# A change to a kernel

A Trainium2 kernel in Tile. Each change is traced through the code before it is run; then its result is given, and at the end why.

## The inputs

From the reference program:

~~~python
D_MODEL = 1024
BATCH = 1
SEQ = 256
DEPTH = 2
N_MIXERS = 2
N_ATTN_LAYERS = (DEPTH + 1) // 2
N_SSD_LAYERS = DEPTH // 2
MEM_LEN = 256
EPS = 1e-6
DA_HEAD_DIM = 64
DA_N_HEADS = D_MODEL // (2 * DA_HEAD_DIM)
DA_QK_WIDTH = DA_N_HEADS * 2 * DA_HEAD_DIM
DA_V_WIDTH = DA_N_HEADS * 2 * DA_HEAD_DIM
DA_IN_WIDTH = 2 * DA_QK_WIDTH + DA_V_WIDTH
Q_BLOCK = 128
ROPE_THETA = 10000.0
SSD_EXPAND = 2
SSD_D_INNER = SSD_EXPAND * D_MODEL
SSD_HEAD_DIM = 64
SSD_N_HEADS = SSD_D_INNER // SSD_HEAD_DIM
SSD_N_GROUPS = 8
SSD_HEADS_PER_GROUP = SSD_N_HEADS // SSD_N_GROUPS
SSD_D_STATE = 128
SSD_CONV_WIDTH = 4
SSD_CONV_DIM = SSD_D_INNER + 2 * SSD_N_GROUPS * SSD_D_STATE
SSD_IN_WIDTH = SSD_D_INNER + SSD_CONV_DIM + SSD_N_HEADS
SSD_CHUNK = 128
XA_N_HEADS = 4
XA_HEAD_DIM = D_MODEL // XA_N_HEADS
FFN_HIDDEN = 2816
kernel_name = "hybrid_diffattn_mamba2_macaron_memxattn"
~~~

The reference program's inputs, by name, type and shape:

~~~text
x: float32 [1, 256, 1024]
mem: float32 [1, 256, 1024]
positions: int32 [1, 256]
ffn1_norm: float32 [2, 1024]
ffn1_w_gate: float32 [2, 1024, 2816]
ffn1_w_up: float32 [2, 1024, 2816]
ffn1_w_down: float32 [2, 2816, 1024]
mix_norm: float32 [2, 1024]
da_w_in: float32 [1, 1024, 3072]
da_lambda_q1: float32 [1, 64]
da_lambda_k1: float32 [1, 64]
da_lambda_q2: float32 [1, 64]
da_lambda_k2: float32 [1, 64]
da_subln: float32 [1, 128]
da_w_out: float32 [1, 1024, 1024]
ssd_w_in: float32 [1, 1024, 6176]
ssd_conv_w: float32 [1, 4, 4096]
ssd_conv_b: float32 [1, 4096]
ssd_dt_bias: float32 [1, 32]
ssd_A_log: float32 [1, 32]
ssd_D: float32 [1, 32]
ssd_gnorm: float32 [1, 2048]
ssd_w_out: float32 [1, 2048, 1024]
xa_norm: float32 [2, 1024]
xa_mem_norm: float32 [2, 1024]
xa_w_q: float32 [2, 1024, 1024]
xa_w_kv: float32 [2, 1024, 2048]
xa_w_o: float32 [2, 1024, 1024]
ffn2_norm: float32 [2, 1024]
ffn2_w_gate: float32 [2, 1024, 2816]
ffn2_w_up: float32 [2, 1024, 2816]
ffn2_w_down: float32 [2, 2816, 1024]
final_norm: float32 [1024]
~~~

## The kernel

This version passes the check below. Parts that the changes do not touch are left out, as marked.

~~~python
from contextlib import ExitStack
import concourse.bass as bass
import concourse.tile as tile
from concourse import mybir
from concourse._compat import with_exitstack
F32 = mybir.dt.float32
F32R = mybir.dt.float32r
BF16 = mybir.dt.bfloat16
I32 = mybir.dt.int32
AF = mybir.ActivationFunctionType
ALU = mybir.AluOpType
AX = mybir.AxisListType
# ... lines 13 to 42 left out
def trunk(ctx, tc, a, out):
# ... lines 44 to 69 left out
    load_x(0)
    warm = slot("warm")
    nc.vector.memset(warm, 0.0)
    cst = const.tile([P, C_W - P], F32, name="cst")
    triu = cst[:, C_TRIU - P:C_TRIU]
    neghalf = const.tile([P, 16], F32, name="neghalf")
    nc.gpsimd.memset(neghalf, -0.5)
    class Pipe:
        def __init__(self):
            self.t = 0.0
            self.q = []
        def after(self, us, f):
            self.q.append((self.t + us, f))
        def pe(self, us):
            self.t += us
            while True:
                due = [e for e in self.q if e[0] <= self.t]
                if not due:
                    return
                self.run(min(due, key=lambda e: e[0]))
        def when(self, us, cond, f):
            self.after(us, lambda: f() if cond() else self.when(0.6, cond, f))
        def run(self, e):
            self.q.remove(e)
            e[1]()
        def need(self, lst, i):
            while i >= len(lst) or lst[i] is None:
                e = min(self.q, key=lambda e: e[0])
                self.t = max(self.t, e[0])
                self.run(e)
            return lst[i]
    pipe = Pipe()
    units = []
    written = []
    class W:
        def __init__(self, src, k0, nk, c0, n):
            self.src, self.k0, self.nk, self.c0, self.n = src, k0, nk, c0, n
            self.t = None
        def load(self, k=None, nk=None):
            if k is None:
                if self.t is not None:
                    return
                k, nk = 0, self.nk
            if self.t is None:
                t = wp.tile([P, 2048], F32, name="w", tag="w")
                self.t = t[:, :self.nk * self.n].rearrange("p (k c) -> p k c", c=self.n)
            r0 = (self.k0 + k) * P
            nc.sync.dma_start(self.t[:, k:k + nk, :], self.src[r0:r0 + nk * P, self.c0:self.c0 + self.n]
                              .rearrange("(k p) c -> p k c", p=P))
    class Pair:
        def __init__(self, parts, k0):
            self.parts, self.k0 = parts, k0
            self.t = None
        def load(self):
            if self.t is not None:
                return
            self.t = wp.tile([P, 2048], F32, name="w", tag="w").rearrange("p (k c) -> p k c", c=512)
            o = 0
            for src, c0, n in self.parts:
                nc.sync.dma_start(self.t[:, :, o:o + n], src[self.k0 * P:(self.k0 + 4) * P, c0:c0 + n]
                                  .rearrange("(k p) c -> p k c", p=P))
                o += n
    class Sum:
        def __init__(self, l, r, into=None):
            self.l, self.r, self.into, self.k0 = l, r, into, 0
            self.t = None
        def load(self):
            if self.t is not None:
                return
            self.l.load()
            if self.into is None:
                self.r.load()
                self.t = wp.tile([P, 2048], F32, name="w", tag="w").rearrange("p (k c) -> p k c", c=512)
            else:
                self.t = self.l.t
            w = self.r
            if self.into == "dma":
                for k in (0, 2):
                    r0 = (w.k0 + k) * P
                    nc.gpsimd.dma_start(self.t[:, k:k + 2, :], w.src[r0:r0 + 2 * P, w.c0:w.c0 + w.n]
# ... lines 150 to 156 stand in the diff
            self.hi = None
        def split(self):
            if self.hi is not None:
                return
            hi = hp.tile([P, 1024], F32R, name="whi", tag="hi")
            lo = hp.tile([P, 1024], F32R, name="wlo", tag="lo")
            ncol = sum(n for _, _, n in self.parts)
            self.hi, self.lo = (t[:, :self.nk * ncol].rearrange("p (k c) -> p k c", c=ncol) for t in (hi, lo))
            o = 0
            for w, c0, n in self.parts:
                w.load()
                src = w.t[:, self.k0 - w.k0:self.k0 - w.k0 + self.nk, c0:c0 + n]
                hv = self.hi[:, :, o:o + n]
                nc.scalar.copy(hv, src)
                self.eng.tensor_tensor(self.lo[:, :, o:o + n], src, hv.bitcast(F32), op=ALU.subtract)
                o += n
    grans = []
    done = [0]
    def ready(n):
        while done[0] < min(len(grans), n):
            grans[done[0]].split()
            done[0] += 1
    def use(gr):
        for g in gr:
            ready(g.at + AHEAD + 1)
            yield g
    def run_units():
        for gs, _ in units:
            for g in gs:
                g.at = len(grans)
                grans.append(g)
        E = mybir.EngineType
        with tc.manual_schedule(engines={E.PE, E.DVE, E.Activation, E.SP}):
            begin(first_norm)
            for gs, f in units[:2]:
                f(*gs)
        for gs, f in units[2:written[0]]:
            f(*gs)
        with tc.manual_schedule(engines={E.PE}):
            for gs, f in units[written[0]:written[1]]:
                f(*gs)
        for gs, f in units[written[1]:]:
            f(*gs)
    def mm3(o, lh, ll, rh, rl, start, stop, onto=False):
        nc.tensor.matmul(o, lhsT=lh, rhs=rh, start=start, stop=False, skip_group_check=onto)
        nc.tensor.matmul(o, lhsT=lh, rhs=rl, start=False, stop=False, skip_group_check=onto)
        nc.tensor.matmul(o, lhsT=ll, rhs=rh, start=False, stop=stop, skip_group_check=onto)
    def proj(kind, src, c0, ncol, norm, name, fins, eng=None):
        nk = 2048 // ncol
        ws = [W(src, k, nk, c0, ncol) for k in range(0, KT, nk)]
        for i, fin in enumerate(fins):
            def run(*gr, fin=fin):
                ps = v2(acc(name))
                for g in use(gr):
                    for k in range(g.nk):
                        kt = g.k0 + k
                        xh, xl = pipe.need(norm.x, kt)
                        for j in range(2):
                            js = slice(j * P, (j + 1) * P)
                            flags = (kt == 0 and j == 0, kt == KT - 1 and j == 1)
                            if kind == "a":
                                mm3(ps[:, j, :], g.hi[:, k, js], g.lo[:, k, js], xh, xl, *flags)
                            else:
                                mm3(ps[:, j, :], xh[:, js], xl[:, js], g.hi[:, k, :], g.lo[:, k, :], *flags)
                        pipe.pe(0.72)
                fin(ps)
            units.append(([Gran(k, 4, (ws[k // nk], 256 * i, 256), eng=eng if k and not i else None) for k in (0, 4)], run))
    def columns(src, c0, norm, name, fins):
        ws = [W(src, k, 4, c0, 512) for k in (0, 4)]
        out = []
        for i, fin in enumerate(fins):
            box = []
            for k0 in (0, 4):
                def step(g, fin=fin, box=box):
                    if not box:
                        box.append(v2(acc(name)))
                    for k in range(g.nk):
                        kt = g.k0 + k
                        xh, xl = pipe.need(norm.x, kt)
                        for j in range(2):
                            js = slice(j * P, (j + 1) * P)
                            mm3(box[0][:, j, :], g.hi[:, k, js], g.lo[:, k, js], xh, xl,
                                kt == 0 and j == 0, kt == KT - 1 and j == 1)
                        pipe.pe(0.72)
                    if g.k0:
                        fin(box[0])
                out.append((Gran(k0, 4, (ws[k0 // 4], 256 * i, 256)), step))
        return out
    def wide(parts, norm, name, fin, eng=None, single=False):
        ws = [[W(src, k, 4, c0, n) for k in range(0, KT, 4)] for src, c0, n in parts]
        def run(*gr):
            ps = [acc(name) for _ in range(2)]
            for g in use(gr):
                for k in range(g.nk):
                    kt = g.k0 + k
                    xh, xl = pipe.need(norm.x, kt)
                    if single and kt < 4:
                        for i, (l, r) in enumerate(((xh, g.hi), (xl, g.hi), (xh, g.lo))):
                            for t in range(2):
                                nc.tensor.matmul(ps[t], lhsT=l[:, t * P:(t + 1) * P], rhs=r[:, k, :],
                                                 start=kt == 0 and i == 0, stop=False)
                        pipe.pe(1.36)
                        continue
                    for t in range(2):
                        ts = slice(t * P, (t + 1) * P)
                        mm3(ps[t], xh[:, ts], xl[:, ts], g.hi[:, k, :], g.lo[:, k, :], kt == 0, kt == KT - 1)
                        pipe.pe(0.68)
            fin(ps)
        cut = [(k, 1) for k in range(KT)] if single else ((0, 2), (2, 2), (4, 2), (6, 2))
        units.append(([Gran(k, nk, *((w[k // 4], 0, n) for w, (_, _, n) in zip(ws, parts)),
                            eng=eng if k in ((3, 5) if single else (6,)) else None) for k, nk in cut], run))
    def stream(parts, norm, name, fin):
        ws = [Pair(parts, k) for k in range(0, KT, 4)]
        ps = []
        def step(g):
            if not ps:
                ps.extend(acc(name) for _ in range(2))
            for k in range(g.nk):
                kt = g.k0 + k
                xh, xl = pipe.need(norm.x, kt)
                for t in range(2):
                    ts = slice(t * P, (t + 1) * P)
                    mm3(ps[t], xh[:, ts], xl[:, ts], g.hi[:, k, :], g.lo[:, k, :], kt == 0, kt == KT - 1)
                    pipe.pe(0.68)
            if kt == KT - 1:
# ... lines 282 to 294 stand in the diff
        def s(i):
            return lambda k: tuple(v[:, k * P:(k + 1) * P] for v in pipe.need(mix, i))
        plan = [(x1, s(0)), (b11, a(0, 0)), (b22, s(1)), (x2, s(2)), (b21, a(0, 1)), (x3, s(3)), (x4, a(1, 1))]
        out = []
        for i in order:
            w, lhs = plan[i]
            for k0 in (0, 2):
                def step(g, i=i, lhs=lhs, k0=k0):
                    if not k0:
                        banks[i] = banks[ONTO[i]] if i in ONTO else acc("seven")
                    for k in range(k0, k0 + 2):
                        lh, ll = lhs(k)
                        mm3(banks[i], lh, ll, g.hi[:, k - k0, :], g.lo[:, k - k0, :], k == 0 and i < 2, k == 3, onto=i in ONTO)
                        pipe.pe(0.68)
                    if k0:
                        for w in {0: (x2, x3), 3: (x4,)}.get(i, ()):
                            w.load()
                        after(i, banks)
                out.append((Gran(w.k0 + k0, 2, (w, 0, 512)), step))
        return out
    def share(hosts, s, counts):
        out, hosts = [], list(hosts)
        for i, n in enumerate(counts):
            out += hosts[:n] + s[2 * i:2 * i + 2]
            hosts = hosts[n:]
        return out + hosts
    def weave(steps):
        def run(*gr):
            for g, (_, f) in zip(use(gr), steps):
                f(g)
        units.append(([g for g, _ in steps], run))
    def down(src, half, ks, lhs, banks, first, last):
        def step(g):
            if not banks:
                banks.extend(acc("out") for _ in range(2))
            for k in range(g.nk):
                kt = g.k0 + k
                for t in range(2):
                    xh, xl = pipe.need(lhs, kt)
                    ts = slice(t * P, (t + 1) * P)
                    mm3(banks[t], xh[:, ts], xl[:, ts], g.hi[:, k, :], g.lo[:, k, :], kt == first, kt == end)
                    pipe.pe(0.68)
                if kt == end:
                    last(half, banks)
        end = ks[-1][0] + ks[-1][1] - 1 if last else -1
        return [(Gran(k, 2, (w, 0, 512)), step) for w in [W(src, k0, nk, half * 512, 512) for k0, nk in ks]
                for k in range(w.k0, w.k0 + w.nk, 2)]
    def out_b(src, nkt, lhs, fin, order, hooks={}):
        banks = [[], []]
        first, last = order[0], order[-1] + 3
        def run(*gr, half):
            if not banks[half]:
                banks[half] += [acc("out") for _ in range(2)]
            for g in use(gr):
                for k in range(g.nk):
                    kt = g.k0 + k
                    for t in range(2):
                        xh, xl = pipe.need(lhs, kt)
                        ts = slice(t * P, (t + 1) * P)
                        mm3(banks[half][t], xh[:, ts], xl[:, ts], g.hi[:, k, :], g.lo[:, k, :], kt == first, kt == last)
                        pipe.pe(0.68)
                    if kt == last:
                        fin(half, banks[half])
        for half, k0 in [(c, k) for k in order for c in range(2)]:
            if (half, k0) in hooks:
                units.append(([], hooks[half, k0]))
            w = W(src, k0, 4, half * 512, 512)
            for k in range(k0, k0 + 4, 2):
                units.append(([Gran(k, 2, (w, 0, 512))], lambda *gr, half=half: run(*gr, half=half)))
    def split_act(dst_hi, dst_lo, src, scale):
        if not isinstance(src, (list, tuple)):
            dst_hi, dst_lo, src, scale = [dst_hi], [dst_lo], [src], [scale]
        for h_, s_, c_ in zip(dst_hi, src, scale):
            nc.scalar.activation(h_, s_, AF.Copy, scale=c_)
        for h_, l_, s_, c_ in zip(dst_hi, dst_lo, src, scale):
            nc.vector.scalar_tensor_tensor(l_, s_, c_, h_.bitcast(F32), op0=ALU.mult, op1=ALU.subtract)
    def rpow(src, scale, n, name, eps=EPS):
        m = sm.tile([P, 16], F32, name="msq", tag="msq")
        nc.vector.tensor_scalar(m[:, :n], src, scale, eps, op0=ALU.mult, op1=ALU.add)
        c = sm.tile([P, 16], F32, name=name, tag=name)
        nc.gpsimd.tensor_tensor(c[:, :n], m[:, :n], neghalf[:, :n], op=ALU.pow)
        return c
    def combine(y, out, waits, pre=()):
# ... lines 378 to 380 left out
        def mix(i, l, r, op):
# ... lines 382 to 391 left out
        steps = [*pre, lambda: mix(0, part(1, 0), part(1, 1), ALU.subtract), lambda: cut(0),
                 lambda: mix(2, 0, part(0, 0), ALU.subtract), lambda: mix(1, 2, part(0, 1), ALU.add), lambda: cut(1),
                 lambda: cut(2), lambda: mix(3, part(0, 0), part(1, 0), ALU.subtract), lambda: cut(3)]
        for f, w in zip(steps, waits):
            pipe.after(w, f)
    class Norm:
# ... lines 398 to 407 left out
        def square(self, c):
# ... lines 409 to 412 left out
            if self.n == 2:
                s = sm.tile([P, 16], F32, name="nsum", tag="nsum")
                nc.vector.tensor_tensor(s[:, 0:2], self.ss[:, 0:2], self.ss[:, 2:4], op=ALU.add)
# ... lines 416 to 431 left out
        def put(self, k, *pss):
# ... lines 433 to 435 left out
            if self.mixes:
                if units and self is not first_norm:
# ... lines 438 to 443 left out
        def blocks(self):
# ... lines 445 to 448 left out
            def full(p):
                for j in range(2):
                    xh, xl = self.x[2 * p + j]
                    nc.vector.tensor_tensor(v2(self.y[p])[:, j, :], xh.bitcast(F32), xl.bitcast(F32), op=ALU.add)
# ... lines 453 to 457 left out
        def add(self, c):
# ... lines 459 to 465 left out
    def upd(scale, norm):
        def fin(c, ps):
            for t in range(2):
                if scale == 1.0:
                    nc.vector.tensor_tensor(h[t][c], ps[t], h[t][c], op=ALU.add)
                else:
                    nc.vector.scalar_tensor_tensor(h[t][c], ps[t], scale, h[t][c], op0=ALU.mult, op1=ALU.add)
            norm.add(c)
        return fin
    cols0 = const.tile([P, KT + 1], F32, name="cols0")
    def begin(norm):
# ... lines 477 to 506 left out
        def second():
# ... lines 508 to 512 left out
        pipe.after(2.7, second)
# ... lines 514 to 516 left out
    first_norm = nrm = Norm(cols0, mixes=True)
# ... lines 518 to 560 left out
    def mem_prep():
# ... lines 562 to 566 left out
        nc.vector.tensor_tensor(mss[:, 4:6], mss[:, 0:2], mss[:, 2:4], op=ALU.add)
        nc.vector.tensor_scalar(mcol[:, 2:4], mss[:, 4:6], 1.0 / D, EPS, op0=ALU.mult, op1=ALU.add)
# ... lines 569 to 586 left out
    def lam_col():
# ... lines 588 to 590 left out
        nc.vector.tensor_reduce(lam[:, 0:2], pr, axis=AX.X, op=ALU.add)
# ... lines 592 to 597 left out
    def rope_tables():
# ... lines 599 to 610 left out
        for step in (2.0 ** 19, 2.0 ** 7, 2.0 ** -5):
            big = 1.5 * 2.0 ** 23 * step
            part = work("part", S)
            v.tensor_scalar(part, rest, big, big, op0=ALU.add, op1=ALU.subtract)
# ... lines 615 to 621 left out
            v.tensor_scalar(k, f, 12582912.0, 12582912.0, op0=ALU.add, op1=ALU.subtract)
            v.tensor_tensor(f, f, k, op=ALU.subtract)
            v.scalar_tensor_tensor(f, part, c2, f, op0=ALU.mult, op1=ALU.add)
            if first:
                v.scalar_tensor_tensor(tot, part, c3, f, op0=ALU.mult, op1=ALU.add)
                first = False
            else:
                v.scalar_tensor_tensor(f, part, c3, f, op0=ALU.mult, op1=ALU.add)
                v.tensor_tensor(tot, tot, f, op=ALU.add)
        v.scalar_tensor_tensor(tot, rest, 1.0 / TWO_PI, tot, op0=ALU.mult, op1=ALU.add)
        k = work("whole2", S)
        v.tensor_scalar(k, tot, 12582912.0, 12582912.0, op0=ALU.add, op1=ALU.subtract)
        v.tensor_tensor(tot, tot, k, op=ALU.subtract)
        neg = work("neg", S)
        v.scalar_tensor_tensor(neg, tot, -1.0, tot, op0=ALU.mult, op1=ALU.max)
        v.tensor_scalar(neg, neg, -1.0, 0.25, op0=ALU.mult, op1=ALU.add)
        v.tensor_scalar(tot, tot, TWO_PI, 3.1415925, op0=ALU.mult, op1=ALU.min)
        v.tensor_scalar(tot, tot, -3.1415925, None, op0=ALU.max)
        nc.scalar.activation(cos.rearrange("p t f -> p (t f)"), neg, AF.Sin, scale=TWO_PI)
        nc.scalar.activation(sin.rearrange("p t f -> p (t f)"), tot, AF.Sin)
    def ffn_hidden(nm, l, norm, fin, tail, extra=None):
        hid = [None] * NHT
        box = {}
        def gated(c, ps, n):
            def run():
                box[c] = [work("gs") for _ in range(2)]
                for t in range(2):
                    nc.scalar.activation(box[c][t][:, :n], ps[t][:, :n], AF.Silu, scale=norm.col[:, t:t + 1])
            return run
        def gate_fin(c):
            def fin(ps):
                if c == 0:
                    pipe.after(T["gate"], gated(c, ps, 512))
                else:
                    gated(c, ps, 512)()
            return fin
        def up_fin(c, o=0, n=512):
            def fin(ps):
                if o:
                    gated(c, ps, n)()
                us = box.pop(c)
                for t in range(2):
                    nc.vector.scalar_tensor_tensor(us[t][:, :n], ps[t][:, o:o + n], norm.col[:, t:t + 1], us[t][:, :n],
                                                   op0=ALU.mult, op1=ALU.mult)
                pipe.after(T["hid"], lambda: turn(c, us, n))
                extras(c)
            return fin
        def extras(c):
            for i in (2 * c, 2 * c + 1):
                if extra and i in extra:
                    extra[i]()
        def seven_fin(c):
            us, t = {}, {}
            def after(i, b):
                v = nc.vector
                def copy():
                    t[i] = work(f"p{i}")
                    nc.scalar.copy(t[i], b[i])
                def c12():
                    us[0] = t[3]
                    v.tensor_tensor(us[0], b[2], t[3], op=ALU.subtract)
                    nc.scalar.copy(b[2], t[1])
                    nc.scalar.activation(us[0], us[0], AF.Silu, scale=norm.col[:, 0:1])
                def c22():
                    us[1] = t[0]
                    v.tensor_tensor(t[0], t[0], b[5], op=ALU.subtract)
                    nc.scalar.activation(t[0], t[0], AF.Silu, scale=norm.col[:, 1:2])
                    if c == 4:
                        extras(6)
                def up(r):
                    v.scalar_tensor_tensor(us[r], b[i], norm.col[:, r:r + 1], us[r], op0=ALU.mult, op1=ALU.mult)
                    if r:
                        pipe.after(T["hid"], lambda: turn(c, [us[0], us[1]], 512))
                        extras(c)
                pipe.after(0.7, {0: copy, 1: copy, 3: copy, 2: c12, 5: c22, 4: lambda: up(0), 6: lambda: up(1)}[i])
            return after
        def turn(c, us, n):
            for i in range(0, n // P, 2):
                tp = v2(small_ps("htp"))
                for j in range(2):
                    for t in range(2):
                        nc.tensor.transpose(tp[:, j, t * P:(t + 1) * P], us[t][:, (i + j) * P:(i + j + 1) * P], ident)
                hi = v2(slot("hid_hi", F32R))
                lo = v2(slot("hid_lo", F32R))
                nc.scalar.copy(hi, tp)
                nc.vector.tensor_tensor(lo, tp, hi.bitcast(F32), op=ALU.subtract)
                for j in range(2):
                    hid[4 * c + i + j] = (hi[:, j, :], lo[:, j, :])
        wg, wu = a[nm + "_w_gate"][l], a[nm + "_w_up"][l]
        wide([(wg, 0, 512)], norm, "gate", gate_fin(0), **({} if units else dict(single=True, eng=nc.gpsimd)))
        c = HID // 512
        half = stream([(wg, c * 512, 256), (wu, c * 512, 256)], norm, "gateup", up_fin(c, 256, 256))
        five, six = [0, 1, 1, 1, 1, 0, 1], [1, 1, 1, 1, 1, 0, 1]
# ... lines 715 to 721 stand in the diff
        wd = a[nm + "_w_down"][l]
        def part(half, ps):
            def go():
                for t in range(2):
                    nc.vector.scalar_tensor_tensor(h[t][half], ps[t], 0.5, h[t][half], op0=ALU.mult, op1=ALU.add)
            pipe.after(0.7, go)
        d0 = down(wd, 0, [(0, 4), (20, 2), (4, 4), (8, 4), (12, 4), (16, 4)], hid, [], 0, fin)
        d1 = down(wd, 1, [(0, 4), (20, 2), (4, 4), (8, 4)], hid, [], 0, part)
        for i, j in ((0, 2), (2, 3), (3, 5), (5, 7)):
# ... lines 731 to 737 stand in the diff
        tail = tail(hid, wd)
        weave(steps + d0[7:9] + tail[:1] + d0[9:] + tail[1:])
    def ffn(nm, l, norm, nxt, extra=None):
        fin = upd(0.5, nxt)
        ffn_hidden(nm, l, norm, fin, lambda hid, wd: down(wd, 1, [(12, 4), (16, 4)], hid, [], 12, fin), extra)
    def diff_attention(norm, nxt, kv):
        w_in = a["da_w_in"][0]
        tab = {}
        qk = {}
        ats = {}
        ot = [None] * 8
        held = []
        def tables():
            t = const.tile([P, 6, 32], F32, name="cossinr")
            for i in range(2):
                nc.vector.tensor_scalar(t[:, i, :], cos[:, i, :], norm.col[:, i:i + 1], None, op0=ALU.mult)
                nc.vector.tensor_scalar(t[:, 2 + i, :], sin[:, i, :], norm.col[:, i:i + 1], None, op0=ALU.mult)
            nc.vector.tensor_scalar(t[:, 4:6, :], t[:, 2:4, :], -1.0, None, op0=ALU.mult)
            tab["t"] = t
        def rope(ps, key):
            b4 = [P, 8, 2, 32]
            r = "p (h x f) -> p h x f"
            rot = []
            for t in range(2):
                c, s, n = (tab["t"][:, i + t, :] for i in (0, 2, 4))
                x = ps[t].rearrange(r, x=2, f=32)
                t1, t2 = slot("rt1"), slot("rt2")
                nc.vector.tensor_tensor(t1.rearrange(r, x=2, f=32), x, c.unsqueeze(1).unsqueeze(1).broadcast_to(b4), op=ALU.mult)
                o = t2.rearrange(r, x=2, f=32)
                b3 = [P, 8, 32]
                nc.vector.tensor_tensor(o[:, :, 0, :], x[:, :, 1, :], n.unsqueeze(1).broadcast_to(b3), op=ALU.mult)
                nc.vector.tensor_tensor(o[:, :, 1, :], x[:, :, 0, :], s.unsqueeze(1).broadcast_to(b3), op=ALU.mult)
                nc.gpsimd.tensor_tensor(t1, t1, t2, op=ALU.add)
                rot.append(t1)
            def turn():
                for i in range(2):
                    tp = v2(small_ps("qkt"))
                    for j in range(2):
                        for t in range(2):
                            f = (2 * i + j) * P
                            nc.tensor.transpose(tp[:, j, t * P:(t + 1) * P], rot[t][:, f:f + P], ident)
                    q = v2(slot("qk"))
                    nc.scalar.copy(q, tp)
                    qk[key[0], 2 * key[1] + i] = q
                if key[0] == "k":
                    for i in range(4):
                        pipe.after(T["probs"][i], lambda i=i: probs(2 * key[1] + i // 2, i % 2))
            pipe.after(T["rot"], turn)
        def proj_fin(key):
            def fin(ps):
                if key == ("k", 1):
                    kv.fetch()
                if not tab:
                    def late():
                        tables()
                        rope(ps, key)
                    pipe.after(T["gate"], late)
                    return
                rope(ps, key)
            return fin
        def probs(c, j):
            q, k = qk["q", c], qk["k", c]
            st = sm.tile([P, 16], F32, name="st", tag="st")
            ps = []
            sc = [acc("sc") for _ in range(2)]
            rows = [slice(64 * b, 64 * b + 64) for b in range(2)]
            for b, r in enumerate(rows):
                nc.tensor.matmul(sc[b][:, 0:128], lhsT=q[r, j, 0:128], rhs=k[r, j, 0:128], start=True, stop=False)
            for b, r in enumerate(rows):
                nc.tensor.matmul(sc[b][:, 128:384], lhsT=q[r, j, 128:256], rhs=k[r, j, :], start=False, stop=False)
            for b in range(2):
                nc.tensor.matmul(sc[b].rearrange("p (i k) -> p i k", k=P)[:, 0:3:2, :], lhsT=id_bf, rhs=mask_bf,
                                 start=False, stop=True)
            for b in range(2):
                s = sc[b]
                nc.vector.tensor_reduce(st[:, 2 * b:2 * b + 1], s[:, 0:128], axis=AX.X, op=ALU.max, negate=True)
                nc.vector.tensor_reduce(st[:, 2 * b + 1:2 * b + 2], s[:, 128:384], axis=AX.X, op=ALU.max, negate=True)
                nc.vector.tensor_scalar(st[:, 4 + 2 * b:6 + 2 * b], st[:, 2 * b:2 * b + 2], 0.125, None, op0=ALU.mult)
                p = work("p", 384)
                nc.scalar.activation(p[:, 0:128], s[:, 0:128], AF.Exp, scale=0.125,
# ... lines 818 to 823 left out
            for qb, sl in ((0, slice(0, 128)), (1, slice(128, 384))):
                nc.vector.tensor_scalar(ps[0][:, sl], ps[0][:, sl], st[:, 12 + qb:13 + qb], None, op0=ALU.mult)
                nc.vector.scalar_tensor_tensor(ps[0][:, sl], ps[1][:, sl], st[:, 14 + qb:15 + qb], ps[0][:, sl],
                                               op0=ALU.mult, op1=ALU.add)
# ... lines 828 to 878 left out
        out_b(a["da_w_out"][0], KT, ot, upd(1.0, nxt), (0, 4), {(0, 0): kv.fetch, (0, 4): kv.mix})
# ... lines 880 to 885 left out
    class MemKV:
# ... lines 887 to 897 left out
        def mix(self):
# ... lines 899 to 931 left out
    def cross_attention(l, norm, kv, nxt):
# ... lines 933 to 1009 left out
        weave(share(q, seven((wkv, 1024), (wkv, 1536), kv.x, kv.s, mv_fin()), [2, 1, 1, 2, 1, 1, 0]))
        out_b(a["xa_w_o"][l], KT, ot, upd(1.0, nxt), (4, 0))
    def ssd(norm, nxt, kv):
# ... lines 1013 to 1048 left out
        def dt_steps(pd):
# ... lines 1050 to 1054 left out
            for t in range(2):
                v.tensor_tensor(xd[:, t, :], pd[t], dtb, op=ALU.add)
            v.scalar_tensor_tensor(u, xd, -1.0, xd, op0=ALU.mult, op1=ALU.min)
            tc.keep_in_program_order(nc.scalar.activation(nega, alog, AF.Exp))
            def second():
                nc.scalar.activation(u, u, AF.Exp)
                pipe.after(1.0, third)
            def third():
                v.tensor_scalar(s, u, 2.0, None, op0=ALU.add)
# ... lines 1064 to 1067 left out
                for c in (15, 13, 11, 9, 7, 5, 3):
                    v.scalar_tensor_tensor(dt, dt, 2.0 / c, s2, op0=ALU.add, op1=ALU.mult)
                v.scalar_tensor_tensor(dt, dt, 2.0, s, op0=ALU.add, op1=ALU.mult)
                v.scalar_tensor_tensor(dt, xd, 0.0, dt, op0=ALU.max, op1=ALU.add)
# ... lines 1072 to 1075 left out
            pipe.after(1.0, second)
# ... lines 1077 to 1114 left out
        def conv(ps, ch, name, wait):
# ... lines 1116 to 1124 left out
            def others(j):
                for k in (2, 1, 0):
                    d = 3 - k
                    v.scalar_tensor_tensor(o[:, j, d:], ps[:, j, :S - d], tap(k, j), o[:, j, d:],
                                           op0=ALU.mult, op1=ALU.add)
# ... lines 1130 to 1132 left out
        def silu2(dst, src, keep, eng):
            th = work("th")
            if isinstance(src, list):
                for t in range(2):
                    nc.scalar.activation(th[:, t * S:(t + 1) * S], src[t], AF.Tanh, scale=0.5)
                for t in range(2):
                    v.scalar_tensor_tensor(dst[:, t, :], th[:, t * S:(t + 1) * S], 1.0, src[t], op0=ALU.add, op1=ALU.mult)
            else:
                th = v2(th)
                nc.scalar.activation(th, src, AF.Tanh, scale=0.5)
                eng.scalar_tensor_tensor(dst, th, 1.0, keep, op0=ALU.add, op1=ALU.mult)
# ... lines 1144 to 1158 left out
        def group(g):
# ... lines 1160 to 1209 left out
            def inner():
# ... lines 1211 to 1218 left out
                def go():
# ... lines 1220 to 1222 left out
                    v.tensor_tensor(s["y"], py, s["xn"], op=ALU.add)
                    pipe.when(3.2, lambda: "zs" in s, state)
                pipe.after(evac, go)
            def state():
# ... lines 1227 to 1231 left out
                def gate():
                    yo = work("yo", S)
                    v.scalar_tensor_tensor(r4(yo), r4(pof), 0.5, b4(eacs[:, hs]), op0=ALU.mult, op1=ALU.mult)
                    v.tensor_tensor(y[:, 1, :], y[:, 1, :], yo, op=ALU.add)
# ... lines 1236 to 1284 left out
        out_b(a["ssd_w_out"][0], 16, yt, upd(1.0, nxt), (0, 4, 8, 12), {(1, 4): kv.fetch, (0, 8): kv.prep, (1, 8): kv.mix})
        written.append(len(units))
    def last(norm):
# ... lines 1288 to 1300 left out
        def evac(o, t, q):
            yv = y[t][q // 2][:, q % 2 * 256:q % 2 * 256 + 256]
            nc.vector.scalar_tensor_tensor(yv, o, 0.5, yv, op0=ALU.mult, op1=ALU.add)
# ... lines 1304 to 1306 left out
            if q == 2:
                nc.vector.tensor_reduce(fss[:, 8 + t:9 + t], fss[:, 4 * t:4 * t + 3], axis=AX.X, op=ALU.add)
                nc.vector.tensor_scalar(fss[:, 8 + t:9 + t], fss[:, 8 + t:9 + t], 1.0 / D, EPS,
                                        op0=ALU.mult, op1=ALU.add)
            rc = fss[:, 12 + t:13 + t]
            if q == 3:
                nc.vector.scalar_tensor_tensor(fss[:, 10 + t:11 + t], fss[:, 4 * t + 3:4 * t + 4], 1.0 / D,
                                               fss[:, 8 + t:9 + t], op0=ALU.mult, op1=ALU.add)
# ... lines 1315 to 1379 left out
    data = {nm: np.ascontiguousarray(p[nm]) for nm in _INS}
# ... lines 1381 to 1398 left out
def kernel(**inputs):
# ... lines 1400 to 1403 left out
    for nm, v in _pack(inputs).items():
        arrays[f"in_{nm}_dram"] = v
        aps[nm] = nc.dram_tensor(f"in_{nm}_dram", v.shape, mybir.dt.from_np(v.dtype), kind="ExternalInput").ap()
# ... lines 1407 to 1411 left out
~~~

## The check

Each version is built for the chip and then run in the instruction-level simulator with its race detector on. The run must end, and the outputs must be finite and agree with the reference within bounds. A version can fail by a data race, a semaphore race, a deadlock, NaN or inf, wrong values, a read of memory that it has not written, or a refusal by the build. The simulator fills memory that was never written with NaN and refuses most reads of bytes that still belong to an earlier tile. Tile gives a tile its slot at its first write; tiles of one tag take their slots in the order in which the code first writes them, while other ready work may be reordered; a deadlock over slots is found when the kernel is built. The race detector takes semaphore waits and drains, with what follows from them, as order. Queue order serves between TensorE's matmuls and transposes, except in the row-tile case below; on another engine it does not order a compute instruction's write after an earlier compute instruction's read, whatever the distance. It also counts as data races, when nothing orders them, two engines on one PSUM bank and 32-partition quadrant, reads included; two matmuls from different row tiles of one tiling mode into one bank and quadrant; and two Pool instructions in which different Q7 cores both read or both write the same 16 partitions, the cores being counted from each operand's start partition. A wait on an engine's compute instruction covers its earlier compute instructions. Most reads of SBUF or PSUM bytes last written under another tensor's name are refused, padding included.

## Change 1, to the kernel above

~~~diff
--- before.py
+++ after.py
@@ -150,7 +150,11 @@
                                         .rearrange("(k p) c -> p k c", p=P), accum_op=ALU.add)
             else:
                 w.load()
-                nc.vector.tensor_tensor(self.t, self.l.t, w.t, op=ALU.add)
+                if self.into != "pool":
+                    nc.vector.tensor_tensor(self.t, self.l.t, w.t, op=ALU.add)
+                    return
+                for k in range(4):
+                    nc.gpsimd.tensor_tensor(self.t[:, k, :], self.t[:, k, :], w.t[:, k, :], op=ALU.add)
     class Gran:
         def __init__(self, k0, nk, *parts, eng=None):
             self.k0, self.nk, self.parts, self.eng = k0, nk, parts, eng or nc.vector
@@ -282,13 +286,13 @@
                 fin(ps)
         return [(Gran(k, 2, (ws[k // 4], 0, 512)), step) for k in (0, 2, 4, 6)]
     ONTO = {2: 0, 4: 0, 3: 1, 5: 1, 6: 1}
-    def seven(b1, b2, x, mix, after, order=(0, 1, 2, 3, 5, 4, 6), second="dma"):
+    def seven(b1, b2, x, mix, after, order=(0, 1, 2, 3, 5, 4, 6), second="dma", third="dma"):
         b11, b21 = (W(b1[0], k, 4, b1[1], 512) for k in (0, 4))
         b12, b22 = (W(b2[0], k, 4, b2[1], 512) for k in (0, 4))
         x1 = Sum(b11, b12)
         x2 = Sum(x1, b22, second)
         x4 = Sum(x2, b21, "dma")
-        x3 = Sum(b12, b22, "dma")
+        x3 = Sum(b12, b22, third)
         banks = {}
         def a(t, h):
             return lambda k: tuple(v[:, t * P:(t + 1) * P] for v in pipe.need(x, 4 * h + k))
@@ -715,7 +719,7 @@
         if norm is first_norm:
             wide([(wu, 0, 512)], norm, "up", up_fin(0))
             n = half + stream([(wg, 512, 512)], norm, "gate", gate_fin(1)) + stream([(wu, 512, 512)], norm, "up", up_fin(1))
-            counts = {2: [5, 1, 1, 1, 1, 1, 1], 3: [1, 1, 2, 1, 1, 1, 1], 4: [1, 1, 1, 1, 1, 1, 1]}
+            counts = {2: [5, 1, 2, 1, 1, 0, 1], 3: [1, 1, 2, 1, 1, 1, 1], 4: [1, 1, 1, 1, 1, 1, 1]}
         else:
             n = stream([(wu, 0, 512)], norm, "up", up_fin(0)) + half
             counts = {1: six, 2: five, 3: six, 4: five}
@@ -731,7 +735,8 @@
             n += d0[i:j] + d1[i:j]
         steps = []
         for c, k in counts.items():
-            s = seven((wu, c * 512), (wg, c * 512), norm.x, norm.s, seven_fin(c), (1, 0, 3, 2, 5, 4, 6), "dve")
+            s = seven((wu, c * 512), (wg, c * 512), norm.x, norm.s, seven_fin(c), (1, 0, 3, 2, 5, 4, 6), "dve",
+                      "pool" if norm is first_norm else "dma")
             steps += share(n[:sum(k)], s, k)
             n = n[sum(k):]
         assert not n
~~~

### Trace

1. Hunks in order.
 - `Sum.load`: the non-DMA branch keeps the DVE add and returns unless `into == "pool"`; then four GpSimd adds run on `[128, 512]` slices of `self.t` and `w.t`, tag "w".
 - `seven`: new argument `third="dma"`, passed to `x3 = Sum(b12, b22, third)`.
 - `counts[2]` changes from `[5,1,1,1,1,1,1]` to `[5,1,2,1,1,0,1]`; it moves host granules, and with them first writes of tags "w", "hi", "work" tiles and PSUM banks.
 - The `seven(...)` call passes "pool" for `first_norm`, else "dma".

2. Which Sums change behaviour? x1 has `into=None`, x2 "dve", x4 "dma". For x1 and x2, `self.into != "pool"` holds, so the same `nc.vector.tensor_tensor` runs and `return` leaves nothing undone. Other callers, such as cross attention, get `third="dma"`. Only x3 of chunks 2, 3 and 4 of the first FFN takes the new path.

3. x3's operands. `into` is not None, so `self.l.load()` returns at once if b12 is loaded, and `self.t = self.l.t`. Then `w = self.r` is b22 and `w.load()` runs. Both are `W` with nk=4, n=512, so each `t` is `[128, 4, 512]` F32. Trips k=0..3 cover columns 0-511, 512-1023, 1024-1535 and 1536-2047, the whole 2048. All operands are SBUF F32, with no PSUM operand, which GpSimd could not take. Elementwise tensor_tensor is an operation the Trainium skill times on that engine.

4. Is either input unwritten? `W.load` DMA-writes all four blocks of b12 before x1 adds it, and of b22 before x2 adds it. If x3.load came first, `w.load()` would still issue the load. The name of the written tile is the name read. This closes.

5. Does the in-place write spoil b12 for x1? The order is (1,0,3,2,5,4,6): b11, x1, x2, b22, x3, b21, x4. x3.load is called at the end of the x1 step, or by an x3 split, and both come after x1's first split, whose `w.load()` emitted x1 = b11 + b12 on DVE. No plan entry reads raw b12 afterwards. The Pool write therefore follows the DVE read in program order, and Tile adds the cross-engine wait for that WAR.

6. Does it spoil b22? Pool only reads b22. The x2 add on DVE and the two b22 splits only read it too. x3's splits read b12's tile after Pool's writes: a RAW across engines that Tile covers. The value is b12 + b22, as the accumulating DMA produced in fp32.

7. Pool against Pool: the Trainium skill says consecutive Pool instructions do not hold the Q7 cores together, and core k serves partitions 16k to 16k+15. All four adds start at partition 0 in every operand, so each core touches its own partitions, and the four slices are disjoint. Different cores never share a block. The later accumulating DMA for x4 goes to x1's tile, not b12's. No race arises here.

8. Do the counts still add up? Hosts: half 4 + gate 4 + up 4 = 12, and the d slices (0,2),(2,3),(3,5),(5,7) give 7 + 7 = 14, so 26. Counts: 5+1+2+1+1+0+1 = 11, unchanged, then 8 and 7, in all 26. `assert not n` holds. A zero count gives `hosts[:0]`, an empty list, and `s[10:12]` still joins.

9. New chunk-2 order, two granules per seven-product: h0-h3, g0, b11, g1, x1, g2, g3, x2, u0, b22, u1, x3, b21, u2, x4. Before: g2, x2, g3, b22, u0, x3, u1, b21, u2, x4. Could slots of tag "w" run out? Before, b22's allocation found x1's tile, b12 and gate's second pair (held for g3): four live with b22. Now, when u's first pair is written, x1's tile, b12 and b22 live on while g3's split has already been emitted: again four with u. At b21, b12's last split and u1's are emitted, leaving x1's tile and b21. The peak does not rise. The bufs value is left out, but equal demand needs none.

10. Is b22 held longer through Pool? Pool's read is emitted beside x2's load or at x3's load; b22's own splits precede x3's in `grans`. In the normal case x3.load follows x2.load at the end of step 0. If AHEAD makes the split route come first, b22 could be kept a little past its splits, only up to the x3 split. The step-0 call is emitted after x1's step, and the b22 splits stand four host or x2 granules (x2 two, g2, g3) plus u0 later, so only a long lookahead changes that; the Pool read even then depends on nothing later. No cycle is formed.

11. Host PSUM banks: u0's two "up" banks come after g3's `gate_fin(1)`, which evacuates immediately for c=1, in both orders. Seven's two banks start at b11 and x1 as before. Demand is the same: 2 + 2.

12. Evacuation timing, since b21 now follows x3 directly. `c12` is queued 0.7 us after b22 ends and must be emitted before b21 adds onto bank 0, because it does `nc.scalar.copy(b[2], t[1])`. Between them stand u1 (1.36) and x3 (2.72), so it runs in u1. Does `c22` suffer? It reads bank 1 after x3; b21 writes bank 0. It becomes due in b21's second 0.68 step, well before x4 writes bank 1. The copy of bank 1 after x2 is due in u0, before x3. The copy of bank 0 after x1 is due in g2, before b22. Copy of bank 1 after b11 is due in g1's two trips, before x2. `t[3]` and `t[1]` exist when c12 runs.

13. Work tiles: `gated(1)` now takes its two tiles before p3 instead of about the same time after. The live set is two gs, p1, p0, p3 in both orders, and `up_fin(1)` still fires at u3 in chunk 3. The lines of `work` are left out, but the set is equal, and each consumer comes later in code.

14. Weighing: the riskiest new access is the in-place Pool add on b12's tile while x1 and x2 have used b12 and b22. It closes on `self.t = self.l.t` with `w.load()` ahead of it and x1's load emitted earlier. The remaining doubt is slot pressure in the moved hosts, where the peak counts match. The forecast is a pass.

Verdict before the run: it passes the check (chance of passing: 88 in 100).

### Result

The version passed the check. It also gave the right result on a Trainium2 chip.

## Why change 1 passed

A near version read memory that it had not written, or went out of bounds:

~~~text
RuntimeError: Attempt to read data for sbuf tensor w_586 (id: 142) accessed memory that's potentially conflicting with
  - w_142 (line 114, id: 42)
~~~

From that version to this one:

~~~diff
--- before.py
+++ after.py
@@ -151,5 +151,5 @@
             else:
                 w.load()
-                if self.into == "dve":
+                if self.into != "pool":
                     nc.vector.tensor_tensor(self.t, self.l.t, w.t, op=ALU.add)
                     return
~~~

The place most easily broken is the shared tail of `Sum.load`, which four kinds of sum now reach or bypass. x1 is built as `Sum(b11, b12)`, so `into` is None and `self.t` is a fresh "w" tile; its sum must come from `self.l.t`. x3 is built with "pool" and has `self.t = self.l.t`, so there the loop may read `self.t[:, k, :]`.

The line `if self.into != "pool":` sends x1 and x2 to the DVE add of `self.l.t` and `w.t`. The near version tested `self.into == "dve"`. x2 still matched, but x1 did not, and fell into the GpSimd loop. There the first access to x1's new tile is a read of bytes last held by an earlier tile of the tag. The message says just this: reading `w_586` conflicts with `w_142`. That w_586 is an x1 tile is likely; the message gives no class.

The rule comes from the check's description and the message: before most reads of it, a tile must be written under its own name. For x3 that holds, because b12 is loaded by `W.load` and already added into x1. Its four Pool adds touch disjoint column slices with all operands at the same start partition, so no two Q7 cores share partitions.

The trace in hindsight. The forecast was right. Step 2 decided it, by sending x1 (`into=None`) to the old DVE add; steps 3 to 5 and 7 close the in-place add for x3. Step 12 has a false number: "Between them stand u1 (1.36)". A stream granule calls `pipe.pe(0.68)` for two k and two t, so u1 is 2.72; x3's 2.72 over its two granules is right, and c12 still runs in u1. The host count of 26 and the sums 11, 8 and 7 recount correctly. Steps 9, 10, 11 and 13 rest on left-out lines: the "w" buffer count, `AHEAD`, `acc` and `work`. The pass settles those doubts for this build.

To carry over. When a shared accumulate branch gains an in-place path, evaluate its condition for every constructor value, None included, and check that any object with a freshly allocated tile never reaches code that reads that tile first.
